# A change to a kernel

A Trainium2 kernel in raw Bass for eight cores. Each change is traced through the code before it is run; then its result is given, and at the end why.

## The inputs

From the reference program:

~~~python
D_MODEL = 1024
BATCH = 4
SEQ = 4096
DEPTH = 2
DEC_BATCH = 32
DEC_SEQ = 32
PAST_LEN = 4096
CHUNK = 64
N_MIXERS = 2
N_ATTN_LAYERS = (DEPTH + 1) // 2
N_GMLP_LAYERS = DEPTH // 2
HEAD_DIM = 64
N_HEADS = D_MODEL // HEAD_DIM
N_KV_HEADS = 4
GQA_GROUP = N_HEADS // N_KV_HEADS
WINDOW = 128
WIN_CHUNKS = WINDOW // CHUNK
QKV_DIM = (N_HEADS + 2 * N_KV_HEADS) * HEAD_DIM
GMLP_CHUNK = 128
GMLP_HALF = 3 * D_MODEL
GMLP_GROUPS = 8
GMLP_GROUP_DIM = GMLP_HALF // GMLP_GROUPS
D_FF = 4 * D_MODEL
PLE_DIM = 256
EPS = 1e-6
NEG_INF = -1e30
kernel_name = 'hybrid_swa_sink_gmlp_stream_step'
def setup_inputs(seed: int = 0) -> dict:
    key = jax.random.key(seed)
    ks = jax.random.split(key, 24)
    f32 = jnp.float32
    nrm = lambda k, shape, scale: jax.random.normal(k, shape, f32) * scale
    win_rows = min(WINDOW, PAST_LEN)
    return {
        'x_prompt': nrm(ks[0], (BATCH, SEQ, D_MODEL), 1.0),
        'x_sample': nrm(ks[1], (DEC_BATCH, DEC_SEQ, D_MODEL), 1.0),
        'p_prompt': nrm(ks[2], (DEPTH, BATCH, SEQ, PLE_DIM), 1.0),
        'p_sample': nrm(ks[3], (DEPTH, DEC_BATCH, DEC_SEQ, PLE_DIM), 1.0),
        'cache_k': nrm(ks[4], (N_ATTN_LAYERS, DEC_BATCH, win_rows, N_KV_HEADS, HEAD_DIM), 1.0),
        'cache_v': nrm(ks[5], (N_ATTN_LAYERS, DEC_BATCH, win_rows, N_KV_HEADS, HEAD_DIM), 1.0),
        'g_mix': 1.0 + nrm(ks[6], (DEPTH, D_MODEL), 0.05),
        'g_ffn': 1.0 + nrm(ks[7], (DEPTH, D_MODEL), 0.05),
        'g_ple': 1.0 + nrm(ks[8], (DEPTH, D_MODEL), 0.05),
        'attn_w_qkv': nrm(ks[9], (N_ATTN_LAYERS, D_MODEL, QKV_DIM), D_MODEL ** -0.5),
        'attn_q_norm': 1.0 + nrm(ks[10], (N_ATTN_LAYERS, HEAD_DIM), 0.05),
        'attn_k_norm': 1.0 + nrm(ks[11], (N_ATTN_LAYERS, HEAD_DIM), 0.05),
        'attn_sinks': nrm(ks[12], (N_ATTN_LAYERS, N_HEADS), 1.0),
        'attn_w_o': nrm(ks[13], (N_ATTN_LAYERS, N_HEADS * HEAD_DIM, D_MODEL), (N_HEADS * HEAD_DIM) ** -0.5),
        'gmlp_w_uv': nrm(ks[14], (N_GMLP_LAYERS, D_MODEL, 2 * GMLP_HALF), D_MODEL ** -0.5),
        'gmlp_v_norm': 1.0 + nrm(ks[15], (N_GMLP_LAYERS, GMLP_HALF), 0.05),
        'gmlp_w_s': nrm(ks[16], (N_GMLP_LAYERS, GMLP_GROUPS, GMLP_CHUNK, GMLP_CHUNK), 0.5 * GMLP_CHUNK ** -0.5),
        'gmlp_b_s': 1.0 + nrm(ks[17], (N_GMLP_LAYERS, GMLP_GROUPS, GMLP_CHUNK), 0.02),
        'gmlp_w_out': nrm(ks[18], (N_GMLP_LAYERS, GMLP_HALF, D_MODEL), GMLP_HALF ** -0.5),
        'ffn_w1': nrm(ks[19], (DEPTH, D_MODEL, D_FF), D_MODEL ** -0.5),
        'ffn_w2': nrm(ks[20], (DEPTH, D_FF, D_MODEL), D_FF ** -0.5),
        'ple_w_proj': nrm(ks[21], (DEPTH, PLE_DIM, D_MODEL), PLE_DIM ** -0.5),
        'ple_w_gate': nrm(ks[22], (DEPTH, D_MODEL, D_MODEL), D_MODEL ** -0.5),
    }
~~~

## The kernel

This version passes the check below. Parts that the changes do not touch are left out, as marked.

~~~python
from contextlib import ExitStack
import numpy as np
import concourse.bass as bass
import concourse.mybir as mybir
from concourse.bass_utils import run_bass_kernel_spmd
F32 = mybir.dt.float32
BF16 = mybir.dt.bfloat16
AF = mybir.ActivationFunctionType
ALU = mybir.AluOpType
AX = mybir.AxisListType
EPS = 1e-6
N_HEADS = 16
SLOPES = [2.0 ** (-8.0 * (h + 1) / N_HEADS) for h in range(N_HEADS)]
NEG = -32768.0
NST = 2
TPS = 8
TP = TPS * 128
TMAX = TP + 128
NTOK = NST * TP + 128
NWB = 6
SLOT = 4096
AW = 73728 // 2
CN_G = 0
CN_QK = 48
CN_QS = 50
CN_SINK = 58
CN_VG = 74
CN_N = 98
GCOL = {"n0": 0, "nh": 0, "gn": 8, "fn0": 16, "fn1": 24, "pn0": 32, "pn1": 40}
def groups_of(st):
    return [(0, 512), (512, 512)] + ([(TP, 128)] if st == NST - 1 else [])
def tiles_of(t0, n):
    return range(t0 // 128, (t0 + n) // 128)
def norm_tail(st, ph, gi):
    out = [("nm", st, ph, gi), ("rs", st, ph, gi)]
    if not ph.startswith("fn"):
        out += [("ap", st, ph, gi, c) for c in range(8)]
    return out
def merged(*parts):
    live = [[list(p), float(t), 0.0] for p, t in parts]
    out = []
    while live:
        s = min(live, key=lambda x: x[2] / x[1])
        if not s[0]:
            live.remove(s)
            continue
        steps, cost = s[0].pop(0)
        s[2] += cost
        out += steps
    return out
def flat(bundles):
    return [s for steps, _ in bundles for s in steps]
def qkv_bundles(st, gi, n, halo=False):
    out, wait = [], []
    chunks = [("kp", st, gi, p) for p in range(2)]
    tiles = [0] if halo else list(tiles_of(*groups_of(st)[gi]))
    cost = 8 * max(n, 128)
    for c in chunks:
        out.append(([c + (0,)] + wait + [c + (1,)], cost))
        wait = [("hb",) + c]
    for t in tiles:
        out.append(([("vp", st, gi, t)] + wait, 8 * 256))
        wait = []
    if not halo:
        for c in range(8):
            q = ("qp", st, gi, c)
            out.append(([q + (0,)] + wait + [q + (1,)], cost))
            wait = [("hb",) + q]
    out.append((wait, 0))
    return out
def rest_norm_bundles(st):
    out = []
    todo = ([("nh", "h")] if st == 0 else []) + [("n0", gi) for gi in range(1, len(groups_of(st)))]
    for ph, gi in todo:
        for c in range(8):
            out.append(([("sq", st, ph, gi, c)], 1024))
        out += [([], 1024), (norm_tail(st, ph, gi), 0)]
    return out
def attn_bundles(st, tiles):
    units = [(t, g) for t in tiles for g in range(4)]
    out = []
    for i in range(len(units) + 3):
        if i < len(units):
            for half in range(2):
                out.append(([("sc", st) + units[i] + (half,)], 1024))
        if 2 <= i < len(units) + 2:
            out.append(([("pv", st) + units[i - 2]], 1024))
        if i >= 3 and units[i - 3][1] == 3:
            out.append(([("tr", st, units[i - 3][0])], 1024))
    return out
def sample_bundles(st):
    out = []
    for g in range(4):
        for kt in range(5):
            out.append(([("ss", st, g, kt)], 1024))
        out.append(([("spv", st, g)], 2560))
    out.append(([("tr", st, TPS)], 1024))
    return out
def wo_bundles(st, gi, n):
    out = []
    for dc in range(8):
        steps = [("wo", st, gi, dc), ("cp", st, "fn0", gi, dc), ("sq", st, "fn0", gi, dc)]
        out.append((steps, 8 * max(n, 128)))
    out.append((norm_tail(st, "fn0", gi), 0))
    return out
def blocks8(kind, st, tag, ph, ng):
    seq = [(dc, gi) for dc in range(6) for gi in range(ng)] + [(dc, gi) for gi in range(ng) for dc in (6, 7)]
    out, wait = [], []
    for dc, gi in seq:
        out.append((kind, st) + tag + (dc, gi))
        out += wait
        if kind == "wx":
            out.append(("cp", st, ph, gi, dc))
        out.append(("sq", st, ph, gi, dc))
        wait = norm_tail(st, ph, gi) if dc == 7 else []
    return out, wait
def ffn_steps(st, l, wait):
    ng = len(groups_of(st))
    out = []
    for f in range(32):
        for gi in range(ng):
            out.append(("w1", st, l, f, gi))
            out += wait
            wait = []
    more, wait = blocks8("w2", st, (l,), "pn%d" % l, ng)
    return out + more, wait
def ple_bundles(st, l, gi, n, wait):
    out = []
    for dc in range(8):
        steps = [("pg", st, l, gi, dc)]
        if dc == 1 or (dc == 0 and n < 512):
            steps += wait
            wait = []
        if l == 0 and dc >= 1:
            steps.append(("sq", st, "gn", gi, dc - 1))
        out.append((steps, 10 * max(n, 128)))
    wait = []
    if l == 0:
        wait = [("sq", st, "gn", gi, 7)] + norm_tail(st, "gn", gi)
    return out, wait
def gmlp_steps(st, wait):
    grp = groups_of(st)
    ng = len(grp)
    out = []
    for gi in range(ng):
        for j in range(2):
            for i, t in enumerate(tiles_of(*grp[gi])):
                out.append(("vv", st, gi, j, t))
                if wait and i == 1:
                    out += wait
                    wait = []
    for j in range(2, 8):
        for gi in range(ng):
            out += [("vv", st, gi, j, t) for t in tiles_of(*grp[gi])]
    out += [("rv", st, gi) for gi in range(ng)]
    queue = []
    for g in range(8):
        for j in range(3):
            for gi in range(ng):
                out.append(("uu", st, g, j, gi))
                queue.append(("sp", st, g, j, gi))
                if len(queue) > 6:
                    out.append(queue.pop(0))
    out += queue
    more, wait = blocks8("wx", st, (), "fn1", ng)
    return out + more, wait
def stage_order(st):
    last = st == NST - 1
    grp = groups_of(st)
    ng = len(grp)
    out = [("begin", st)]
    if st == 0:
        for c in range(8):
            out.append(("sq", 0, "n0", 0, c))
        out += norm_tail(0, "n0", 0)
    out += merged((qkv_bundles(st, 0, 512), 65536 + 8192), (rest_norm_bundles(st), 9500 * (ng - 1)))
    if st == 0:
        out += flat(qkv_bundles(0, "h", 128, halo=True))
    rest = [b for gi in range(1, ng) for b in qkv_bundles(st, gi, grp[gi][1])]
    out += merged((attn_bundles(st, range(0, 4)), 58000), (rest, 74000 * (1.25 if last else 1)))
    out += merged((attn_bundles(st, range(4, 8)), 58000), (wo_bundles(st, 0, 512), 33000))
    if not last:
        out.append(("halo", st))
        out += flat(wo_bundles(st, 1, 512))[:-2]
    else:
        out += merged((sample_bundles(st), 31000), (wo_bundles(st, 1, 512), 33000))
        out += flat(wo_bundles(st, 2, 128))[:-2]
    steps, wait = ffn_steps(st, 0, norm_tail(st, "fn0", ng - 1))
    out += steps
    for gi in range(ng):
        bundles, wait = ple_bundles(st, 0, gi, grp[gi][1], wait)
        out += flat(bundles)
    steps, wait = gmlp_steps(st, wait)
    out += steps
    steps, wait = ffn_steps(st, 1, wait)
    out += steps
    for gi in range(ng):
        bundles, wait = ple_bundles(st, 1, gi, grp[gi][1], wait)
        if not last and gi == 1:
            pre = [([("sq", 1, "n0", 0, c)], 1500) for c in range(8)]
            pre.append((norm_tail(1, "n0", 0), 1500))
            out += merged((bundles, 41000), (pre, 24000))
        else:
            out += flat(bundles)
    return out
ORDER = [s for st in range(NST) for s in stage_order(st)]
class Count:
    def __init__(self):
        self.n = 0
        self.at = {}
    def mark(self, key):
        self.n += 1
        self.at[key] = self.n
    def __getitem__(self, key):
        return self.at[key]
WBLOCKS = []
# ... lines 217 to 226 left out
WIDX = {b: i for i, b in enumerate(WBLOCKS)}
def weights_of(s):
    k, st = s[0], s[1]
# ... lines 230 to 248 left out
BANK = {}
FULL = {}
STAT = Count()
SQ = Count()
RING = {}
RINGREL = {}
SU = Count()
ACCREL = {}
RS = Count()
AP = Count()
NA = Count()
RH = Count()
AD = Count()
ADREL = {}
HID = Count()
H = Count()
PU = {}
PUREL = {}
PR = Count()
US = Count()
SSQ = Count()
RVD = Count()
RVA = Count()
GN = Count()
VG = Count()
WLAST = {}
def tabulate():
# ... lines 276 to 278 left out
    def take(key, banks, name=None):
        name = name or tuple(banks)
        i = ring.get(name, 0)
        ring[name] = i + 1
        b = banks[i % len(banks)]
        used[b] += 1
        BANK[key] = (b, used[b])
        if key[0] not in ("rs", "hb"):
            filled[b] += 1
            FULL[key] = filled[b]
# ... lines 289 to 293 left out
    for s in ORDER:
        k, st = s[0], s[1]
        if k == "begin":
            pool = [0, 1, 2]
        elif k == "sq":
# ... lines 299 to 302 left out
            else:
                SU.mark(s)
                nring += 1
                RING[s] = nring
                RINGREL[nring] = s if s[4] < 7 else ("nm",) + s[1:4]
            if s[4] == 7 and region[1]:
                user[region] = s
        elif k == "cp":
            NA.mark(s)
        elif k == "nm":
            bank = 5 if s[2] == "nh" else 3 if s[2] == "fn0" else 3 + s[3]
            take(("rs",) + s[1:4], [bank])
            STAT.mark(s)
        elif k == "rs":
            RS.mark(s)
        elif k == "ap":
            AP.mark(s)
            user[2 if s[3] == "h" else s[3], False] = s
        elif k in ("kp", "qp"):
# ... lines 322 to 343 left out
        elif k in ("pv", "spv"):
# ... lines 345 to 397 left out
UKEY = {n: s[1:] for s, n in US.at.items()}
def build_program():
    nc = bass.Bass("TRN2", target_bir_lowering=False)
    def din(name, shape):
        return nc.dram_tensor(name, list(shape), F32, kind="ExternalInput").ap()
    def dout(name, shape):
        return nc.dram_tensor(name, list(shape), F32, kind="ExternalOutput").ap()
# ... lines 405 to 412 left out
    vgd = din("vgd", [3072])
# ... lines 414 to 416 left out
    cbias = din("cbias", [128, 9, 128])
# ... lines 418 to 433 left out
    gvs = dout("gvs", [128, 3072])
    es = ExitStack()
    def sem(name):
        return es.enter_context(nc.semaphore(name))
    def sb(name, shape, dt):
        return es.enter_context(nc.sbuf_tensor(name, list(shape), dt))
# ... lines 440 to 443 left out
    adr = [sb(f"ad{i}", [128, 512], F32) for i in range(3)]
    tp = sb("tp", [128, 512], F32)
    tph = [tp[:, 256 * i:256 * i + 256].bitcast(BF16) for i in range(2)]
    rs_t = sb("rstd", [128, TMAX], F32)
    bias4 = sb("bias4", [128, 9, 128], BF16)
# ... lines 449 to 462 left out
    rsv_t = sb("rsv", [128, 9], F32)
    wring = [sb(f"wr{i}", [128, SLOT], BF16) for i in range(NWB)]
    arena = sb("arena", [128, AW], BF16)
    pb = [es.enter_context(nc.psum_tensor(f"pb{i}", [128, 512], F32)) for i in range(8)]
    def carve(lo, shape, dt):
        n = int(np.prod(shape))
        if dt == F32:
            ap = arena[:, lo // 2:lo // 2 + 2 * n].bitcast(F32)
            assert lo + 4 * n <= 2 * AW
        else:
            ap = arena[:, lo // 2:lo // 2 + n]
            assert lo + 2 * n <= 2 * AW
        if len(shape) == 2:
            ap = ap.rearrange("p (a b) -> p a b", a=shape[0])
        elif len(shape) == 3:
            ap = ap.rearrange("p (a b c) -> p a b c", a=shape[0], b=shape[1])
        return ap
# ... lines 480 to 494 left out
    SLB = 9 * 384 * 2
    gvn = [carve((j + 1) * SLB, [9, 384], BF16) for j in range(8)]
    prd = [carve(g * SLB, [3, TMAX], BF16) for g in range(8)]
    gvall = carve(SLB, [8, 9 * 384], BF16)
    uring = [carve(9 * SLB + i * 1024, [512], BF16) for i in range(8)]
    vgr = [carve(9 * SLB + 8192 + i * 1536, [384], F32) for i in range(2)]
    full = [sem(f"full{b}") for b in range(8)]
    ev = [sem(f"evicted{b}") for b in range(8)]
    stat = sem("stat_mm")
    sqs = sem("square")
    sus = sem("square_summed")
    rss = sem("rstd_set")
    aps = sem("norm_applied")
    nas = sem("h_copied")
    rhs_ = sem("head_rstd")
# ... lines 510 to 523 left out
    vgs = sem("gv_out")
    nvst = sem("v_staged")
    kvi = sem("kv_cleared")
    wl = [sem(f"w_loaded{i}") for i in range(NWB)]
    xl = [[sem(f"x_loaded{gi}_{c}") for c in range(8)] for gi in range(3)]
# ... lines 529 to 531 left out
    cnl = sem("cn_loaded")
    hhl = sem("halo_x_loaded")
    bl = sem("bias_loaded")
    pl = sem("p_loaded")
    wsl = sem("spatial_loaded")
    kcl = sem("cache_loaded")
    vgl = [sem(f"vg_loaded{i}") for i in range(2)]
    gst = [sem(f"gv_stored{i}") for i in range(2)]
    outs = sem("small_stored")
    N_INI = 9
    def span_all(st):
        return TP + (128 if st == NST - 1 else 0)
    P_LOADS = {(0, 0): 16, (0, 1): 32, (1, 0): 48, (1, 1): 64}
    def xcount(st, gi):
        return 16 * (st + 1) if gi < 2 else 16
    def wslot(name, st):
        i = WIDX[name, st]
        return i % NWB, 16 * (i // NWB + 1)
    def wview(name, st, a, b):
        return wring[WIDX[name, st] % NWB][:, 0:a * b].rearrange("p (c f) -> p c f", c=a)
    def hview(s, c):
        _, st, ph, gi = s[:4]
        t0, n = (0, 128) if gi == "h" else groups_of(st)[gi]
        if ph == "nh":
            return hTh[:, c, :]
        if ph == "n0" and st == 1 and gi == 0:
            return xp[:, c, :]
        return hT[:, c, t0:t0 + n]
    def rsview(ph, gi, t0, n):
        return rs_t[:, TP:TP + 128] if ph == "nh" else rs_t[:, t0:t0 + n]
    def accview(st, ph, gi):
        if ph.startswith("pn"):
            return adr[gi][:] if gi < 2 else acc2
        t0, n = (TP, 128) if gi == "h" else groups_of(st)[gi]
        return rs_t[:, t0:t0 + n]
    def span(st, gi):
        return (0, 128) if gi == "h" else groups_of(st)[gi]
    def kjob(st, t, g):
        if t < 0:
            return ("kp", 0, "h", g // 2)
        return ("kp", st, next(i for i, x in enumerate(groups_of(st)) if t in tiles_of(*x)), g // 2)
    def vjob(st, t):
        if t < 0:
            return ("vp", 0, "h", 0)
        return ("vp", st, next(i for i, x in enumerate(groups_of(st)) if t in tiles_of(*x)), t)
    def gi_of(st, t):
        return next(i for i, x in enumerate(groups_of(st)) if t in tiles_of(*x))
    def kv_of(st, t, g):
        if t < 0:
            return khal[:, g, :], vhal[:, g, :]
        return kz[:, g, t * 128:(t + 1) * 128], va[:, t, g, :]
    def pe_program():
        pe = nc.tensor
        seen = set()
        def first(key):
            new = key not in seen
            seen.add(key)
            return new
        def weights(name, st, a, b):
            if first((name, st)):
                slot, value = wslot(name, st)
                pe.wait_ge(wl[slot], value)
            return wview(name, st, a, b)
        def bank(job):
            b, n = BANK[job]
            if n > 1:
                pe.wait_ge(ev[b], n - 1)
            return pb[b], full[b]
        def evicted(job):
            if first(("evicted", job)):
                b, n = BANK[job]
                pe.wait_ge(ev[b], n)
        def normed(st, ph, gi, c):
            if first(("ap", st, ph, gi, c)):
                pe.wait_ge(aps, AP["ap", st, ph, gi, c])
        def copied(st, ph, gi, c):
            if first(("cp", st, ph, gi, c)):
                pe.wait_ge(nas, NA["cp", st, ph, gi, c])
        pe.wait_ge(inis, N_INI)
        for s in ORDER:
            k, st = s[0], s[1]
            if k == "nm":
# ... lines 614 to 618 left out
                last = ("sq", st, ph, gi, 7)
                pe.wait_ge(sus, SU[last])
                pe.matmul(pb[b][:, 0:n], ones_d[:], sqr[(RING[last] - 1) % 3][:, 0:n], start=True, stop=True).then_inc(stat, 1)
            elif k in ("kp", "qp"):
                _, _, gi, c, half = s
# ... lines 624 to 651 left out
            elif k == "sc":
                _, _, t, g, half = s
                if st == 0 and t == 0:
                    if first("bias"):
                        pe.wait_ge(bl, 16)
                if first(("kv", st)):
                    pe.wait_ge(kvi, 3 * (st + 1))
# ... lines 659 to 808 left out
    def act_program():
        act = nc.scalar
        def square(key, src, n):
            i = RING[key]
            if i > 3:
                user = RINGREL[i - 3]
                if user[0] == "sq":
                    act.wait_ge(sus, SU[user])
                else:
                    act.wait_ge(stat, STAT[user])
            act.activation(sqr[(i - 1) % 3][:, 0:n], src, AF.Square).then_inc(sqs, 1)
        def ad_slot(key):
            i = AD[key]
            if i > 3:
                how, of = ADREL[i - 3]
                if how == "job":
                    b, n = BANK[of]
                    act.wait_ge(ev[b], n)
                elif how == "hid":
                    act.wait_ge(hids, HID[of])
                else:
                    act.wait_ge(hs, H[of])
            return adr[(i - 1) % 3]
# ... lines 832 to 834 left out
        for s in ORDER:
            k, st = s[0], s[1]
            if k == "sq":
# ... lines 838 to 843 left out
                elif ph == "n0":
                    act.wait_ge(xl[gi][c], xcount(st, gi))
                elif ph == "fn0":
                    b, use = BANK["wo", st, gi, c]
                    act.wait_ge(ev[b], use)
                elif ph == "fn1":
                    b, use = BANK["wx", st, c, gi]
                    act.wait_ge(ev[b], use)
                elif ph == "gn":
                    act.wait_ge(hs, H["pg", st, 0, gi, c])
                else:
                    act.wait_ge(hs, H["w2", st, int(ph[2]), c, gi])
                if c == 0:
                    if ph.startswith("pn"):
                        act.wait_ge(hids, HID["w1", st, int(ph[2]), 31, len(groups_of(st)) - 1])
                    user = ACCREL[s]
                    if user and user[0] == "ap":
                        act.wait_ge(aps, AP[user])
                    elif user and user[0] == "w2":
                        act.wait_ge(hs, H[user])
                    elif user:
# ... lines 865 to 875 left out
            elif k == "rs":
# ... lines 877 to 879 left out
                b, use = BANK[s]
                act.wait_ge(stat, STAT["nm", st, ph, gi])
                act.activation(r, pb[b][:, 0:n], AF.Ln, bias=epsb[:], scale=1.0).then_inc(ev[b], 1)
                act.wait_ge(ev[b], use)
                act.activation(r, r, AF.Exp, scale=(-1.0 if ph.startswith("fn") else -0.5)).then_inc(rss, 1)
            elif k in ("kp", "qp"):
                if s[4]:
                    b, _ = BANK[s[:4]]
                    n = span(st, s[2])[1]
                    act.wait_ge(full[b], FULL[s[:4]])
                    square(("hb",) + s[:4], pb[b][:, 0:n], n)
            elif k == "hb":
# ... lines 892 to 898 left out
            elif k == "vp":
                _, _, gi, t = s
                b, use = BANK[s]
                act.wait_ge(full[b], FULL[s])
                if gi != "h" and st == NST - 1 and t >= TPS - 1:
                    act.activation(stg[t - TPS + 1], pb[b][:, 0:256], AF.Copy).then_inc(nvst, 1)
                o = vhal[:, :, 0:64] if gi == "h" else va[:, t, :, 0:64]
                act.activation(o, pb[b][:, 0:256].rearrange("p (g d) -> p g d", g=4), AF.Copy).then_inc(ev[b], 1)
            elif k in ("sc", "ss"):
                b, use = BANK[s]
                slot, half = PU[s]
                if PUREL[s] is not None:
                    pvb, _ = BANK[PUREL[s]]
                    act.wait_ge(full[pvb], FULL[PUREL[s]])
                act.wait_ge(full[b], FULL[s])
                n = 256 if k == "sc" else 128
                for i in range(512 // n):
# ... lines 916 to 918 left out
            elif k == "w1":
                n = span(st, s[4])[1]
                b, use = BANK[s]
                r = ad_slot(s)
                act.wait_ge(full[b], FULL[s])
                act.activation(r[:, 0:n], pb[b][:, 0:n], AF.Relu).then_inc(ev[b], 1)
            elif k == "pg":
# ... lines 926 to 928 left out
                if s[3] == 0 and s[4] < 3 and (AD[s] - 1) % 3 < 2:
                    act.wait_ge(sus, SU["sq", st, "pn%d" % s[2], (AD[s] - 1) % 3, 7])
                act.wait_ge(full[b], FULL[s + ("g",)])
                act.activation(r[:, 0:n], pb[b][:, 0:n], AF.Sigmoid).then_inc(ev[b], 1)
            elif k == "vv":
                _, _, gi, j, t = s
                b, use = BANK[s]
                act.wait_ge(full[b], FULL[s])
                act.activation(gvn[j][:, t, :], pb[b][:, 0:384], AF.Gelu_apprx_tanh).then_inc(ev[b], 1)
            elif k == "rv":
                tl = tiles_of(*span(st, s[2]))
# ... lines 940 to 944 left out
            elif k == "uu":
# ... lines 946 to 948 left out
                if i > 8:
                    act.wait_ge(prs, PR[("sp",) + UKEY[i - 8]])
                act.wait_ge(full[b], FULL[s])
                act.activation(uring[(i - 1) % 8][:, 0:n], pb[b][:, 0:n], AF.Gelu_apprx_tanh).then_inc(ev[b], 1)
    def dve_program():
# ... lines 954 to 963 left out
        dve.wait_ge(pinis, 2)
        dve.tensor_copy(identb[:], adr[0][:, 0:128]).then_inc(inis, 1)
        dve.wait_ge(cnl, 16)
        dve.tensor_scalar(gq[:], cnt[:, CN_QS:CN_QS + 8], cnt[:, CN_QK:CN_QK + 1], None, ALU.mult).then_inc(inis, 1)
        dve.wait_ge(inis, N_INI)
        for s in ORDER:
# ... lines 970 to 979 left out
            elif k == "ap":
                _, _, ph, gi, c = s
                t0, n = span(st, gi)
                dve.wait_ge(rss, RS["rs", st, ph, gi])
                o = nTh[:, c, :] if ph == "nh" else nT[:, c, t0:t0 + n]
                g = GCOL[ph] + c
                dve.scalar_tensor_tensor(o, hview(s, c), cnt[:, g:g + 1], rsview(ph, gi, t0, n), ALU.mult, ALU.mult).then_inc(aps, 1)
            elif k == "hb":
                _, kind, sj, gi, p = s
# ... lines 989 to 993 left out
                if kind == "qp":
                    dve.scalar_tensor_tensor(qT[:, p, t0:t0 + n], x[:, 0:n], gq[:, p:p + 1], r[:, 0:n], ALU.mult, ALU.mult).then_inc(ev[b], 1)
                else:
                    if sj == NST - 1 and gi in (1, 2):
                        which, off = (1, 0) if gi == 2 else (0, n - 128)
                        dve.scalar_tensor_tensor(kf32[:, which, p, :], x[:, off:off + 128], cnt[:, CN_QK + 1:CN_QK + 2], r[:, off:off + 128], ALU.mult, ALU.mult).then_inc(kfs, 1)
                    for half in range(2):
                        lo, hi = 64 * half, 64 * half + 64
# ... lines 1002 to 1005 left out
            elif k in ("pv", "spv"):
# ... lines 1007 to 1011 left out
                if nrc == 0:
                    dve.wait_ge(esk, 1)
                dve.wait_ge(full[b], FULL[s])
                dve.tensor_tensor(rc[:], o3[:, :, 64], esink[:, 4 * g:4 * g + 4], ALU.add).then_inc(rcsem, 1)
                dve.wait_ge(rcsem, 2 * nrc + 1)
                dve.reciprocal(rc[:], rc[:]).then_inc(rcsem, 1)
                dve.wait_ge(rcsem, 2 * nrc + 2)
                dve.tensor_tensor(ot[:, g * 256:(g + 1) * 256].rearrange("p (h d) -> p h d", h=4), o3[:, :, 0:64], rc[:].unsqueeze(2).to_broadcast([128, 4, 64]), ALU.mult).then_inc(ev[b], 1)
                nrc += 1
            elif k == "tr":
                t = s[2]
                b, use = BANK[s]
                dve.wait_ge(full[b], FULL[s])
                dve.tensor_copy(qT[:, :, t * 128:(t + 1) * 128], pb[b][:].bitcast(BF16).rearrange("p (c q) -> p c q", c=8)).then_inc(ev[b], 1)
            elif k == "halo":
# ... lines 1027 to 1030 left out
                for i in range(2):
                    dve.tensor_tensor(WtT[:, i, :, :], wsf[:, i, :, :], trl.unsqueeze(1).to_broadcast([128, 8, 128]), ALU.mult).then_inc(setup2, 1)
            elif k in ("wo", "wx"):
                gi, dc = (s[2], s[3]) if k == "wo" else (s[3], s[2])
                t0, n = span(st, gi)
                b, use = BANK[s]
                dve.wait_ge(full[b], FULL[s])
                dve.tensor_tensor(hT[:, dc, t0:t0 + n], pb[b][:, 0:n], hT[:, dc, t0:t0 + n], ALU.add).then_inc(ev[b], 1)
            elif k == "w1":
                _, _, l, f, gi = s
                t0, n = span(st, gi)
                b, use = BANK[s]
                r = adr[(AD[s] - 1) % 3]
                if st == NST - 1 and l == 0 and f == 0:
                    dve.wait_ge(outs, 80)
                if st == NST - 1 and l == 1 and f == 0:
                    dve.wait_ge(gst[0], 64)
                    dve.wait_ge(gst[1], 64)
                if f == 0 and l == 0 and st == 0:
                    dve.wait_ge(setup2, 2)
                dve.wait_ge(ev[b], use)
                dve.tensor_tensor(hid[:, f, t0:t0 + n], r[:, 0:n], r[:, 0:n], ALU.mult).then_inc(hids, 1)
            elif k == "w2":
                _, _, l, dc, gi = s
                t0, n = span(st, gi)
                b, use = BANK[s]
                dve.wait_ge(rss, RS["rs", st, "fn%d" % l, gi])
                dve.wait_ge(full[b], FULL[s])
                if H[s] > 1:
                    dve.wait_ge(hs, H[s] - 1)
                dve.tensor_tensor(tp[:, 0:n], pb[b][:, 0:n], rs_t[:, t0:t0 + n], ALU.mult).then_inc(ev[b], 1)
                dve.wait_ge(ev[b], use)
                dve.tensor_tensor(hT[:, dc, t0:t0 + n], tp[:, 0:n], hT[:, dc, t0:t0 + n], ALU.add).then_inc(hs, 1)
            elif k == "pg":
# ... lines 1065 to 1069 left out
                dve.wait_ge(ev[bg], useg)
                dve.tensor_tensor(r[:, 0:n], pb[b][:, 0:n], r[:, 0:n], ALU.mult).then_inc(ev[b], 1)
                dve.wait_ge(ev[b], use)
                dve.tensor_tensor(hT[:, dc, t0:t0 + n], hT[:, dc, t0:t0 + n], r[:, 0:n], ALU.add).then_inc(hs, 1)
            elif k == "vv":
# ... lines 1075 to 1079 left out
                x = gvn[j][:, t, :]
                dve.scalar_tensor_tensor(tph[SSQ[s] % 2][:, 0:384], x, 1.0, x, ALU.mult, ALU.mult, accum_out=ssq_t[:, t * 8 + j:t * 8 + j + 1]).then_inc(ssqs, 1)
            elif k == "rv":
                tl = tiles_of(*span(st, s[2]))
                gi = s[2]
                for t in tl:
                    dve.wait_ge(ssqs, SSQ["vv", st, gi, 7, t])
                    dve.reduce_sum(rsv_t[:, t:t + 1], ssq_t[:, t * 8:(t + 1) * 8], axis=AX.X).then_inc(rvd, 1)
                dve.wait_ge(rva, RVA[s + ("exp",)])
                for t in tl:
                    if t == TPS:
                        for j in range(8):
                            dve.wait_ge(vgl[j % 2], 16 * (j // 2 + 1))
                            dve.scalar_tensor_tensor(vgr[j % 2], gvn[j][:, t, :], rsv_t[:, t:t + 1], vgr[j % 2], ALU.mult, ALU.mult).then_inc(vgs, 1)
                        dve.wait_ge(vgs, 8)
                    v = gvall[:, :, t * 384:(t + 1) * 384]
                    dve.tensor_scalar(v, v, rsv_t[:, t:t + 1], None, ALU.mult).then_inc(gns, 1)
            elif k == "sp":
                _, _, g, j, gi = s
                t0, n = span(st, gi)
                cc = 3 * g + j
                b, use = BANK[s]
                if PR[s] > 2:
                    dve.wait_ge(prs, PR[s] - 2)
                dve.wait_ge(full[b], FULL[s])
                sg = tph[PR[s] % 2]
                i = 32 if gi == 2 else 128
                x = pb[b][:, 0:n].rearrange("p (t i) -> p t i", i=i)
                bias = bbc[:, g * 128:g * 128 + i].unsqueeze(1).to_broadcast([128, n // i, i])
                dve.scalar_tensor_tensor(sg[:, 0:n].rearrange("p (t i) -> p t i", i=i), x, cnt[:, CN_VG + cc:CN_VG + cc + 1], bias, ALU.mult, ALU.add).then_inc(ev[b], 1)
                dve.wait_ge(ev[b], use)
                ub, un = BANK[("uu",) + s[1:]]
                dve.wait_ge(ev[ub], un)
                u = uring[(US[("uu",) + s[1:]] - 1) % 8]
                dve.tensor_tensor(prd[g][:, j, t0:t0 + n], u[:, 0:n], sg[:, 0:n], ALU.mult).then_inc(prs, 1)
    def pool_program():
        pool = nc.gpsimd
        pool.memset(adr[0][:, 0:128], 0.0).then_inc(pinis, 1)
        pool.wait_ge(pinis, 1)
        pool.affine_select(out=adr[0][:, 0:128], in_=adr[0][:, 0:128], pattern=[[-1, 128]], compare_op=ALU.not_equal, fill=1.0, base=0, channel_multiplier=1).then_inc(pinis, 1)
        source = {"wkv": w_kv, "wq0": w_q[0], "wq1": w_q[1], "wo0": w_o[0], "wo1": w_o[1]}
        for j in range(8):
            source.update({"v%d" % j: w_v[j], "u%d" % j: w_u[j], "x%d" % j: w_x[j]})
            for l in range(2):
                source.update({"a%d%d" % (l, j): w_1[l, j], "b%d%d" % (l, j): w_2[l, j]})
        for l in range(2):
            source.update({"p%d" % l: w_p[l], "g%d0" % l: w_g[l, 0], "g%d1" % l: w_g[l, 1]})
        def load_p(st, l):
            n = span_all(st)
            pool.dma_start(out=pT[:, :, 0:n], in_=pTd[l, :, :, st * TP:st * TP + n]).then_inc(pl, 16)
        def load_block(i):
            name, st = WBLOCKS[i]
            src = source[name]
            if i >= NWB:
                gone = WBLOCKS[i - NWB]
                b, _ = BANK[WLAST[gone]]
                pool.wait_ge(full[b], FULL[WLAST[gone]])
                if gone == ("g01", 0):
                    load_p(0, 1)
                elif gone == ("g11", 0):
                    load_p(1, 0)
                    pool.dma_start(out=kcz, in_=ckz.rearrange("p b g k -> p b (g k)")).then_inc(kcl, 16)
                    pool.wait_ge(kvi, 7)
                    for b4 in range(4):
                        pool.dma_start(out=vca[:, b4, :, 0:64], in_=cvv[:, b4, :, :]).then_inc(kcl, 16)
                elif gone == ("g01", 1):
                    load_p(1, 1)
            a, f = src.shape[1], src.shape[2]
            pool.dma_start(out=wview(name, st, a, f), in_=src).then_inc(wl[i % NWB], 16)
        for i in range(NWB):
            load_block(i)
        pool.dma_start(out=bias4[:], in_=cbias).then_inc(bl, 16)
        load_p(0, 0)
        after = {}
        for i in range(NWB, len(WBLOCKS)):
            job = WLAST[WBLOCKS[i - NWB]]
            after.setdefault(job[:-1] if job[0] == "pg" else job, []).append(i)
        for s in ORDER:
            if s[0] == "sq" and s[4] > 0:
                _, st, ph, gi, c = s
                n = span(st, gi)[1]
                x = sqr[(RING[s] - 1) % 3][:, 0:n]
                pool.wait_ge(sqs, SQ[s])
                if c > 1:
                    pool.wait_ge(sus, SU["sq", st, ph, gi, c - 1])
                pool.tensor_tensor(x if c == 7 else accview(st, ph, gi), accview(st, ph, gi), x, ALU.add).then_inc(sus, 1)
            job = s[:4] if s[0] == "qp" and s[4] else s
            for i in after.pop(job, []):
                load_block(i)
        assert not after
    def sp_program():
        sp = nc.sync
        def load_x(st, gi, c):
            t0, n = groups_of(1)[gi]
            sp.dma_start(out=hT[:, c, t0:t0 + n], in_=xT[:, c, st * TP + t0:st * TP + t0 + n]).then_inc(xl[gi][c], 16)
        sp.dma_start(out=cnt[:], in_=cn).then_inc(cnl, 16)
        for c in range(8):
            load_x(0, 0, c)
        sp.dma_start(out=hTh, in_=xhT).then_inc(hhl, 16)
        for c in range(8):
            load_x(0, 1, c)
        sp.dma_start(out=wsf, in_=wsT.rearrange("s p g i -> p s g i")).then_inc(wsl, 16)
        sp.dma_start(out=trl, in_=trilT).then_inc(wsl, 16)
        sp.dma_start(out=bbc[:], in_=bsd.partition_broadcast(128)).then_inc(wsl, 16)
        sp.dma_start(out=nks0, in_=ck[:, 32:128, :]).then_inc(outs, 16)
        sp.dma_start(out=nvs0, in_=cv[:, 32:128, :]).then_inc(outs, 16)
        for c in range(8):
            load_x(1, 2, c)
        for s in ORDER:
            k, st = s[0], s[1]
            if k == "vp" and s[2] != "h" and st == NST - 1 and s[3] >= TPS - 1:
                i = s[3] - TPS + 1
                sp.wait_ge(nvst, i + 1)
                sp.dma_start(out=nvs1 if i else nvp, in_=stg[i]).then_inc(outs, 16)
            elif k == "hb" and s[1:] == ("kp", NST - 1, 2, 1):
                sp.wait_ge(kfs, 4)
                sp.dma_start(out=nkT, in_=kf32).then_inc(outs, 16)
            elif k == "rv" and s[2] == 2:
                for j in range(10):
                    if j >= 2:
                        sp.wait_ge(vgs, j - 1)
                        sp.dma_start(out=gvs[:, (j - 2) * 384:(j - 1) * 384], in_=vgr[j % 2]).then_inc(gst[j % 2], 16)
                    if j < 8:
                        if j >= 2:
                            sp.wait_ge(gst[j % 2], 16 * (j // 2))
                        else:
                            b, _ = BANK["vv", st, 0, 0, 0]
                            sp.wait_ge(full[b], FULL["vv", st, 0, 0, 0])
                        sp.dma_start(out=vgr[j % 2], in_=vgd[j * 384:(j + 1) * 384].partition_broadcast(128)).then_inc(vgl[j % 2], 16)
            elif k == "w2" and s == ("w2", 0, 1, 7, 1):
                sp.wait_ge(hs, H[s])
                for c in range(8):
                    sp.dma_start(out=xp[:, c, :], in_=xT[:, c, TP:TP + 512]).then_inc(xpl[c], 16)
            elif k == "pg" and s[2] == 1:
                _, _, _, gi, dc = s
                t0, n = span(st, gi)
                sp.wait_ge(hs, H[s])
                sp.dma_start(out=yT[:, dc, st * TP + t0:st * TP + t0 + n], in_=hT[:, dc, t0:t0 + n]).then_inc(ys[gi][dc] if gi < 2 else ys2, 16)
                if st == 0 and dc == 7:
                    for c in range(8):
                        sp.wait_ge(ys[gi][c], 16)
                        load_x(1, gi, c)
        for gi in range(2):
            for c in range(8):
                sp.wait_ge(ys[gi][c], 32)
        sp.wait_ge(ys2, 128)
        sp.wait_ge(outs, 80)
        for i in range(2):
            sp.wait_ge(gst[i], 64)
    sp_program()
    pool_program()
    act_program()
    dve_program()
    pe_program()
    es.close()
# ... lines 1235 to 1243 left out
    cbias = np.stack([prev, own, prev0, own, s_own] + sc, axis=1).astype(np.float32)
# ... lines 1245 to 1250 left out
_PROG = {}
def make_in_maps(inp, n_cores):
# ... lines 1253 to 1257 left out
    def kblocks(w, cols):
        k, n = w.shape
        return np.ascontiguousarray(w.reshape(k // 128, 128, n // cols, cols).transpose(2, 1, 0, 3))
# ... lines 1261 to 1271 left out
    qk = np.stack([np.tile(f(inp["attn_q_norm"])[0], 2), np.tile(f(inp["attn_k_norm"])[0], 2)], 1)
    shared = dict(
        vgd=f(inp["gmlp_v_norm"])[0], wsT=wsT, bsd=f(inp["gmlp_b_s"])[0].reshape(-1),
# ... lines 1275 to 1313 left out
    gvs = np.zeros((1, 4 * n_cores, 32, 3072), np.float32)
# ... lines 1315 to 1329 left out
        gvs[0, s] = r["gvs"].reshape(4, 32, 3072)
    return (y_prompt, y_sample, nkp, nvp, nks, nvs, gvs)
def kernel(**inputs):
    n_cores = 8
    if "p" not in _PROG:
        _PROG["p"] = build_program()
    nc = _PROG["p"]
    in_maps = make_in_maps(inputs, n_cores)
    res = run_bass_kernel_spmd(nc, in_maps, core_ids=list(range(n_cores)))
    return assemble(res.results, n_cores)
~~~

## The check

Each version is built for the chip and then run in the instruction-level simulator with its race detector on. The run must end, and the outputs must be finite and agree with the reference within bounds. A version can fail by a data race, a semaphore race, a deadlock, NaN or inf, wrong values, a read of memory that it has not written, or a refusal by the build. The simulator fills memory that was never written with NaN and refuses most reads of bytes that still belong to an earlier tile.

## Change 1, to the kernel above

~~~diff
--- before.py
+++ after.py
@@ -31,11 +31,16 @@
     return [(0, 512), (512, 512)] + ([(TP, 128)] if st == NST - 1 else [])
 def tiles_of(t0, n):
     return range(t0 // 128, (t0 + n) // 128)
-def norm_tail(st, ph, gi):
-    out = [("nm", st, ph, gi), ("rs", st, ph, gi)]
+def norm_tail(st, ph, gi, lag=0):
+    out = [[] for _ in range(lag)] + [[("nm", st, ph, gi), ("rs", st, ph, gi)]]
     if not ph.startswith("fn"):
-        out += [("ap", st, ph, gi, c) for c in range(8)]
+        out += [[("ap", st, ph, gi, c), ("ap", st, ph, gi, c + 1)] for c in range(0, 8, 2)]
     return out
+def unslot(slots):
+    return [s for slot in slots for s in slot]
+def pairwise(x, y):
+    n = max(len(x), len(y))
+    return [(x[i] if i < len(x) else []) + (y[i] if i < len(y) else []) for i in range(n)]
 def merged(*parts):
     live = [[list(p), float(t), 0.0] for p, t in parts]
     out = []
@@ -68,14 +73,9 @@
             wait = [("hb",) + q]
     out.append((wait, 0))
     return out
-def rest_norm_bundles(st):
-    out = []
-    todo = ([("nh", "h")] if st == 0 else []) + [("n0", gi) for gi in range(1, len(groups_of(st)))]
-    for ph, gi in todo:
-        for c in range(8):
-            out.append(([("sq", st, ph, gi, c)], 1024))
-        out += [([], 1024), (norm_tail(st, ph, gi), 0)]
-    return out
+def rest_norm_bundles(st, ph, gi):
+    out = [([("sq", st, ph, gi, c)], 1024) for c in range(8)]
+    return out + [([], 2048)] + [(slot, 512) for slot in norm_tail(st, ph, gi)]
 def attn_bundles(st, tiles):
     units = [(t, g) for t in tiles for g in range(4)]
     out = []
@@ -96,13 +96,14 @@
         out.append(([("spv", st, g)], 2560))
     out.append(([("tr", st, TPS)], 1024))
     return out
-def wo_bundles(st, gi, n):
+def wo_bundles(st, gi, n, wait=()):
     out = []
     for dc in range(8):
         steps = [("wo", st, gi, dc), ("cp", st, "fn0", gi, dc), ("sq", st, "fn0", gi, dc)]
+        if dc == 1:
+            steps += wait
         out.append((steps, 8 * max(n, 128)))
-    out.append((norm_tail(st, "fn0", gi), 0))
-    return out
+    return out, unslot(norm_tail(st, "fn0", gi))
 def blocks8(kind, st, tag, ph, ng):
     seq = [(dc, gi) for dc in range(6) for gi in range(ng)] + [(dc, gi) for gi in range(ng) for dc in (6, 7)]
     out, wait = [], []
@@ -112,31 +113,34 @@
         if kind == "wx":
             out.append(("cp", st, ph, gi, dc))
         out.append(("sq", st, ph, gi, dc))
-        wait = norm_tail(st, ph, gi) if dc == 7 else []
-    return out, wait
+        wait = unslot(norm_tail(st, ph, gi)) if dc == 7 and gi == 0 else []
+    return out, [norm_tail(st, ph, gi, gi if ng == 3 else 1) for gi in range(1, ng)]
 def ffn_steps(st, l, wait):
     ng = len(groups_of(st))
     out = []
     for f in range(32):
         for gi in range(ng):
             out.append(("w1", st, l, f, gi))
-            out += wait
-            wait = []
-    more, wait = blocks8("w2", st, (l,), "pn%d" % l, ng)
-    return out + more, wait
+            out += wait.pop(0) if wait else []
+    more, tails = blocks8("w2", st, (l,), "pn%d" % l, ng)
+    return out + more, tails
 def ple_bundles(st, l, gi, n, wait):
     out = []
     for dc in range(8):
         steps = [("pg", st, l, gi, dc)]
-        if dc == 1 or (dc == 0 and n < 512):
-            steps += wait
-            wait = []
+        steps += wait.pop(0) if wait else []
         if l == 0 and dc >= 1:
             steps.append(("sq", st, "gn", gi, dc - 1))
+        if dc == 7:
+            steps += unslot(wait)
         out.append((steps, 10 * max(n, 128)))
-    wait = []
-    if l == 0:
-        wait = [("sq", st, "gn", gi, 7)] + norm_tail(st, "gn", gi)
+    return out, [[("sq", st, "gn", gi, 7)], []] + norm_tail(st, "gn", gi) if l == 0 else []
+def gate_bundles(st, l, tails):
+    grp = groups_of(st)
+    out, wait = [], []
+    for gi in range(len(grp)):
+        bundles, wait = ple_bundles(st, l, gi, grp[gi][1], pairwise(tails[gi] if gi < len(tails) else [], wait))
+        out += [list(steps) for steps, _ in bundles]
     return out, wait
 def gmlp_steps(st, wait):
     grp = groups_of(st)
@@ -144,15 +148,16 @@
     out = []
     for gi in range(ng):
         for j in range(2):
-            for i, t in enumerate(tiles_of(*grp[gi])):
+            for t in tiles_of(*grp[gi]):
                 out.append(("vv", st, gi, j, t))
-                if wait and i == 1:
-                    out += wait
-                    wait = []
+                out += wait.pop(0) if wait else []
+    order = [2, 0, 1] if ng == 3 else [0, 1]
     for j in range(2, 8):
-        for gi in range(ng):
+        for gi in order:
             out += [("vv", st, gi, j, t) for t in tiles_of(*grp[gi])]
-    out += [("rv", st, gi) for gi in range(ng)]
+            if j == 7 and gi == 2:
+                out.append(("rv", st, gi))
+    out += [("rv", st, gi) for gi in range(2)]
     queue = []
     for g in range(8):
         for j in range(3):
@@ -162,47 +167,54 @@
                 if len(queue) > 6:
                     out.append(queue.pop(0))
     out += queue
-    more, wait = blocks8("wx", st, (), "fn1", ng)
-    return out + more, wait
+    more, tails = blocks8("wx", st, (), "fn1", ng)
+    return out + more, unslot_pairs(tails)
+def unslot_pairs(tails):
+    wait = []
+    for t in tails:
+        wait = pairwise(wait, t)
+    return wait
 def stage_order(st):
     last = st == NST - 1
     grp = groups_of(st)
     ng = len(grp)
     out = [("begin", st)]
     if st == 0:
-        for c in range(8):
-            out.append(("sq", 0, "n0", 0, c))
-        out += norm_tail(0, "n0", 0)
-    out += merged((qkv_bundles(st, 0, 512), 65536 + 8192), (rest_norm_bundles(st), 9500 * (ng - 1)))
-    if st == 0:
+        out += [("sq", 0, "n0", 0, c) for c in range(8)]
+        out += unslot(norm_tail(0, "n0", 0))
+        out += merged((qkv_bundles(0, 0, 512), 40960), (rest_norm_bundles(0, "nh", "h"), 12800))
         out += flat(qkv_bundles(0, "h", 128, halo=True))
-    rest = [b for gi in range(1, ng) for b in qkv_bundles(st, gi, grp[gi][1])]
+    else:
+        out += flat(qkv_bundles(st, 0, 512))
+    rest = []
+    for gi in range(1, ng):
+        rest += rest_norm_bundles(st, "n0", gi) + qkv_bundles(st, gi, grp[gi][1])
     out += merged((attn_bundles(st, range(0, 4)), 58000), (rest, 74000 * (1.25 if last else 1)))
-    out += merged((attn_bundles(st, range(4, 8)), 58000), (wo_bundles(st, 0, 512), 33000))
+    wo, wait = wo_bundles(st, 0, 512)
+    out += merged((attn_bundles(st, range(4, 8)), 58000), (wo, 33000))
+    wo, wait = wo_bundles(st, 1, 512, wait)
     if not last:
         out.append(("halo", st))
-        out += flat(wo_bundles(st, 1, 512))[:-2]
+        out += flat(wo)
     else:
-        out += merged((sample_bundles(st), 31000), (wo_bundles(st, 1, 512), 33000))
-        out += flat(wo_bundles(st, 2, 128))[:-2]
-    steps, wait = ffn_steps(st, 0, norm_tail(st, "fn0", ng - 1))
+        out += merged((sample_bundles(st), 31000), (wo, 33000))
+        wo, wait = wo_bundles(st, 2, 128, wait)
+        out += flat(wo)
+    steps, tails = ffn_steps(st, 0, [[], wait])
     out += steps
-    for gi in range(ng):
-        bundles, wait = ple_bundles(st, 0, gi, grp[gi][1], wait)
-        out += flat(bundles)
+    gates, wait = gate_bundles(st, 0, tails)
+    out += unslot(gates)
     steps, wait = gmlp_steps(st, wait)
     out += steps
-    steps, wait = ffn_steps(st, 1, wait)
+    steps, tails = ffn_steps(st, 1, wait)
     out += steps
-    for gi in range(ng):
-        bundles, wait = ple_bundles(st, 1, gi, grp[gi][1], wait)
-        if not last and gi == 1:
-            pre = [([("sq", 1, "n0", 0, c)], 1500) for c in range(8)]
-            pre.append((norm_tail(1, "n0", 0), 1500))
-            out += merged((bundles, 41000), (pre, 24000))
-        else:
-            out += flat(bundles)
-    return out
+    gates, _ = gate_bundles(st, 1, tails)
+    if not last:
+        for c in range(8):
+            gates[4 + c].append(("sq", 1, "n0", 0, c))
+        for i, slot in enumerate(norm_tail(1, "n0", 0)):
+            gates[(13, 14, 14, 15, 15)[i]] += slot
+    return out + unslot(gates)
 ORDER = [s for st in range(NST) for s in stage_order(st)]
 class Count:
     def __init__(self):
@@ -310,7 +322,7 @@
         elif k == "cp":
             NA.mark(s)
         elif k == "nm":
-            bank = 5 if s[2] == "nh" else 3 if s[2] == "fn0" else 3 + s[3]
+            bank = 5 if s[2] == "nh" else 3 if s[2] in ("n0", "fn0") else 3 + s[3]
             take(("rs",) + s[1:4], [bank])
             STAT.mark(s)
         elif k == "rs":
@@ -498,6 +510,7 @@
     gvall = carve(SLB, [8, 9 * 384], BF16)
     uring = [carve(9 * SLB + i * 1024, [512], BF16) for i in range(8)]
     vgr = [carve(9 * SLB + 8192 + i * 1536, [384], F32) for i in range(2)]
+    vgr += [a[:, 0:384] for a in adr] + [rs_t[:, 384 * i:384 * i + 384] for i in range(3)]
     full = [sem(f"full{b}") for b in range(8)]
     ev = [sem(f"evicted{b}") for b in range(8)]
     stat = sem("stat_mm")
@@ -535,8 +548,8 @@
     pl = sem("p_loaded")
     wsl = sem("spatial_loaded")
     kcl = sem("cache_loaded")
-    vgl = [sem(f"vg_loaded{i}") for i in range(2)]
-    gst = [sem(f"gv_stored{i}") for i in range(2)]
+    vgl = sem("vg_loaded")
+    gst = sem("gv_stored")
     outs = sem("small_stored")
     N_INI = 9
     def span_all(st):
@@ -854,6 +867,8 @@
                 else:
                     act.wait_ge(hs, H["w2", st, int(ph[2]), c, gi])
                 if c == 0:
+                    if ph == "fn1" and st == NST - 1:
+                        act.wait_ge(gst, 128)
                     if ph.startswith("pn"):
                         act.wait_ge(hids, HID["w1", st, int(ph[2]), 31, len(groups_of(st)) - 1])
                     user = ACCREL[s]
@@ -1044,8 +1059,7 @@
                 if st == NST - 1 and l == 0 and f == 0:
                     dve.wait_ge(outs, 80)
                 if st == NST - 1 and l == 1 and f == 0:
-                    dve.wait_ge(gst[0], 64)
-                    dve.wait_ge(gst[1], 64)
+                    dve.wait_ge(gst, 128)
                 if f == 0 and l == 0 and st == 0:
                     dve.wait_ge(setup2, 2)
                 dve.wait_ge(ev[b], use)
@@ -1088,9 +1102,9 @@
                 dve.wait_ge(rva, RVA[s + ("exp",)])
                 for t in tl:
                     if t == TPS:
+                        dve.wait_ge(vgl, 128)
                         for j in range(8):
-                            dve.wait_ge(vgl[j % 2], 16 * (j // 2 + 1))
-                            dve.scalar_tensor_tensor(vgr[j % 2], gvn[j][:, t, :], rsv_t[:, t:t + 1], vgr[j % 2], ALU.mult, ALU.mult).then_inc(vgs, 1)
+                            dve.scalar_tensor_tensor(vgr[j], gvn[j][:, t, :], rsv_t[:, t:t + 1], vgr[j], ALU.mult, ALU.mult).then_inc(vgs, 1)
                         dve.wait_ge(vgs, 8)
                     v = gvall[:, :, t * 384:(t + 1) * 384]
                     dve.tensor_scalar(v, v, rsv_t[:, t:t + 1], None, ALU.mult).then_inc(gns, 1)
@@ -1145,11 +1159,18 @@
                 elif gone == ("g01", 1):
                     load_p(1, 1)
             a, f = src.shape[1], src.shape[2]
+            if i == 0:
+                for c in range(4):
+                    pool.wait_ge(xl[0][c], 16)
+            if i == 3:
+                pool.dma_start(out=bias4[:], in_=cbias).then_inc(bl, 16)
+                for c in range(8):
+                    pool.wait_ge(xl[1][c], 16)
             pool.dma_start(out=wview(name, st, a, f), in_=src).then_inc(wl[i % NWB], 16)
+            if i == NWB - 1:
+                load_p(0, 0)
         for i in range(NWB):
             load_block(i)
-        pool.dma_start(out=bias4[:], in_=cbias).then_inc(bl, 16)
-        load_p(0, 0)
         after = {}
         for i in range(NWB, len(WBLOCKS)):
             job = WLAST[WBLOCKS[i - NWB]]
@@ -1175,9 +1196,13 @@
         sp.dma_start(out=cnt[:], in_=cn).then_inc(cnl, 16)
         for c in range(8):
             load_x(0, 0, c)
+        sp.wait_ge(wl[WIDX["wq0", 0]], 16)
         sp.dma_start(out=hTh, in_=xhT).then_inc(hhl, 16)
+        sp.wait_ge(wl[WIDX["wq1", 0]], 16)
         for c in range(8):
             load_x(0, 1, c)
+        for c in range(8):
+            sp.wait_ge(xl[1][c], 16)
         sp.dma_start(out=wsf, in_=wsT.rearrange("s p g i -> p s g i")).then_inc(wsl, 16)
         sp.dma_start(out=trl, in_=trilT).then_inc(wsl, 16)
         sp.dma_start(out=bbc[:], in_=bsd.partition_broadcast(128)).then_inc(wsl, 16)
@@ -1195,17 +1220,13 @@
                 sp.wait_ge(kfs, 4)
                 sp.dma_start(out=nkT, in_=kf32).then_inc(outs, 16)
             elif k == "rv" and s[2] == 2:
-                for j in range(10):
-                    if j >= 2:
-                        sp.wait_ge(vgs, j - 1)
-                        sp.dma_start(out=gvs[:, (j - 2) * 384:(j - 1) * 384], in_=vgr[j % 2]).then_inc(gst[j % 2], 16)
-                    if j < 8:
-                        if j >= 2:
-                            sp.wait_ge(gst[j % 2], 16 * (j // 2))
-                        else:
-                            b, _ = BANK["vv", st, 0, 0, 0]
-                            sp.wait_ge(full[b], FULL["vv", st, 0, 0, 0])
-                        sp.dma_start(out=vgr[j % 2], in_=vgd[j * 384:(j + 1) * 384].partition_broadcast(128)).then_inc(vgl[j % 2], 16)
+                for j in range(8):
+                    sp.wait_ge(vgs, j + 1)
+                    sp.dma_start(out=gvs[:, j * 384:(j + 1) * 384], in_=vgr[j]).then_inc(gst, 16)
+            elif k == "vv" and s == ("vv", NST - 1, 0, 2, 0):
+                sp.wait_ge(aps, AP["ap", st, "gn", 2, 7])
+                for j in range(8):
+                    sp.dma_start(out=vgr[j], in_=vgd[j * 384:(j + 1) * 384].partition_broadcast(128)).then_inc(vgl, 16)
             elif k == "w2" and s == ("w2", 0, 1, 7, 1):
                 sp.wait_ge(hs, H[s])
                 for c in range(8):
@@ -1224,8 +1245,7 @@
                 sp.wait_ge(ys[gi][c], 32)
         sp.wait_ge(ys2, 128)
         sp.wait_ge(outs, 80)
-        for i in range(2):
-            sp.wait_ge(gst[i], 64)
+        sp.wait_ge(gst, 128)
     sp_program()
     pool_program()
     act_program()
~~~

### Trace

1. The hunks in diff order.
- `norm_tail` returns slots, with `lag` empty slots in front. `unslot` and `pairwise` are new helpers.
- `rest_norm_bundles` takes one (ph, gi). `wo_bundles` takes a `wait` and returns its tail separately.
- `blocks8`, `ffn_steps`, `ple_bundles` and the new `gate_bundles` move the steps nm, rs, ap. This touches the `sqr` ring (3 slots), `stat`, `rss` and `aps`.
- `gmlp_steps` puts group 2 first for j >= 2 and `rv` 2 early. `stage_order` reassembles everything.
- The `n0` statistic moves to bank 3.
- `vgr` grows to 8 views, over `adr` and `rs_t`. `vgl` and `gst` become single semaphores.
- ACT waits `gst` 128 before the `fn1` squares; the DVE waits change to match.
- Pool orders the first weight loads by `xl`, and SP orders the x loads by `wl`.
- SP loads all eight `vgr` at `("vv", 1, 0, 2, 0)` and stores them at `rv` 2.

2. Startup: can Pool and SP wait on each other for ever? Pool's block 0 waits `xl[0][0..3]`, which SP issues with no earlier wait. SP then waits `wl[WIDX["wq0", 0]]` and `wl[WIDX["wq1", 0]]`. Pool's block 3 waits `xl[1][c]`, which SP issues after both. There is no cycle as long as wq0 and wq1 have an index below 3. The lines filling `WBLOCKS` are left out, so that condition cannot be read here.

3. `vgr` views: `a[:, 0:384]` fits adr's 512 columns, and `rs_t[:, 768:1152]` ends exactly at TMAX = 1152. Could the loads overwrite something still in use? SP waits `AP["ap", st, "gn", 2, 7]`. That ap waits `rss`, behind which stand the `gn` squares and their `hs` waits, up to `H["pg", 1, 0, 2, 7]`. So the last reads of adr by gate jobs and of `rs_t` by the `gn` aps are over. Carved slots 0 and 1 lie in the arena at 62208 + 8192 to 73472 bytes, below 73728, and the w2 reads of that arena precede the same gate jobs.

4. The counts: eight loads add 16 each, and `dve.wait_ge(vgl, 128)` asks for all of them, so a partial count cannot satisfy it. `gst` reaches 128 in the same way. The next writers of the `rs_t` and adr bytes are the `fn1` c == 0 square into `rs_t` and the w1 Relu into adr. Both follow `act.wait_ge(gst, 128)` in the ACT stream. The Trainium skill's DMA page says only the full increment means that all data has landed, and the totals here are full ones.

5. `gmlp_steps`: `wait` for `gn` 2 has 2 + 5 = 7 slots, and group 0 with j = 0, 1 offers 8 vv steps, so all are emitted before any vv of group 2. `("vv", 1, 0, 2, 0)` exists in ORDER. `("rv", 1, 2)` follows the j = 7 vv of group 2. The tabulation of rv is left out; the printed DVE waits are keyed by name.

6. Tails of `pn`. `blocks8` now returns `[norm_tail(st, ph, gi, gi if ng == 3 else 1) for gi in range(1, ng)]`. For st = 1, ng = 3:
- `tails[0]` is group 1 with lag 1.
- `tails[1]` is group 2 with lag 2.

`gate_bundles` takes `tails[gi]` while issuing the pg jobs of group gi. The tail of group 1 is therefore spread over the gates of group 0, with nm after dc = 1. The tail of group 2 is spread over the gates of group 1: two empty slots, then nm after `("pg", 1, 0, 1, 2)`. In the old code that nm came after dc = 1 of group 0. Is anything between the two places dependent on it?

7. The ring. `square` executes `user = RINGREL[i - 3]` and, for a c = 7 entry, `act.wait_ge(stat, STAT[user])` with user = ("nm", st, ph, gi). Number the entries at the end of w2, l = 0, st = 1, where `blocks8` ends with (6,0), (7,0), (6,1), (7,1), (6,2), (7,2):
- sq pn0 group 1 c 7: R-2
- sq pn0 group 2 c 6: R-1
- sq pn0 group 2 c 7: R, with RINGREL[R] = ("nm", 1, "pn0", 2).

Then come the gates of group 0 with `("sq", st, "gn", gi, dc - 1)`:
- dc = 1: nm of pn0 group 1 is popped, then sq gn 0 c 0. The c = 0 square goes to the accumulator; the branch is left out, but Pool adds only for `s[4] > 0`. A ring entry for it would only bring the problem forward.
- dc = 2: c 1 is R+1, needing R-2. That nm was issued at dc = 1, so it passes.
- dc = 3: c 2 is R+2, needing `sus` of R-1, which passes.
- dc = 4: c 3 is R+3, needing `stat` at STAT["nm", 1, "pn0", 2].

ACT thus stops after the sigmoid of pg (0, dc 4), until PE issues that nm.

8. Can PE reach the nm without ACT? Before it, ORDER holds pg (0,5), (0,6), (0,7), (1,0), (1,1), (1,2). Each has two PSUM jobs: `s + ("g",)`, evicted after the Sigmoid, and `s + ("p",)`, evicted by DVE after `dve.wait_ge(ev[bg], useg)`. Each has n = 512 fp32, which is 2 KiB, a whole bank. Six gates are 12 fills over at most 8 banks. PE's `bank` does `pe.wait_ge(ev[b], n - 1)`, so some bank needs an eviction that only the blocked sigmoid of (0,5) or a later one leads to. The choice of banks inside `tabulate` is left out, but the pigeonhole count does not depend on it.

9. Might another route release ACT? `stat` is incremented only by PE's nm matmuls, and its values follow ORDER. The next nm after that of pn0 group 1 is the very one waited for, since `pairwise` puts the pn0 tail ahead of the `gn` 0 tail in the same slot. ACT cannot step past the wait: the skill's PSUM page calls the ScalarE queue strict FIFO. DVE then waits for ACT's Sigmoid eviction, PE for the evicted bank, and ACT for PE. The cycle is closed.

10. Do the other stages share the fault?
- st = 0 has ng = 2: the group 1 tail is popped at dc = 1 of group 0, before any ring entry needs it.
- l = 1 of st = 0: sq n0 c 7 sits at `gates[11]` and its nm at `gates[13]`, with no ring entry between.
- `fn1` pairs its tails into the first w1 steps, where no square is issued.
- `wo_bundles` issues the previous nm after c = 1, one ring entry later.
- l = 1 of st = 1 issues no `gn` squares.

So the stop occurs once, in stage 1, layer 0.

11. Weighing: the shared `vgr` storage and the single semaphores are ordered by the `gst` and `aps` waits. The ring wait at sq gn 0 c 3 is unsatisfiable on every schedule, because it follows from program order alone. Forecast: the run halts in the first ple of the second stage, with ACT, PE and DVE waiting on each other.

Verdict before the run: it deadlocks (chance of passing: 4 in 100).

### Result

The version deadlocked.

~~~text
DeadlockException: Deadlock detected!
simulate(): machine quiescent with 5 timeline(s) still parked — deadlock:
  Core 0: ACT waits for PE, PE waits for ACT.
  Core 0: ACT is stuck at I-4036 (EventSemaphore, just before kernel.py:832): stat_mm (Sem116) is 73 and must be >= 74. PE I-18407 (Matmult, kernel.py:634) would add 1, but comes 55 instructions after I-18352, where PE is stuck; 9 more instructions would add to it.
  Core 0: PE is stuck at I-18352 (EventSemaphore, just before kernel.py:782): evicted0 (Sem108) is 143 and must be >= 144. ACT I-4052 (Activation, kernel.py:947) would add 1, but comes 16 instructions after I-4036, where ACT is stuck; 89 more instructions would add to it.
  Core 0: SP is stuck at I-163 (EventSemaphore, just before kernel.py:1229): norm_applied (Sem120) is 110 and must be >= 144. DVE I-7494 (TensorScalarPtr, kernel.py:1001) would add 1, but comes 5 instructions after I-7489, where DVE is stuck; 57 more instructions would add to it.
  Core 0: PL is stuck at I-909 (EventSemaphore, just before kernel.py:1186): square (Sem117) is 231 and must be >= 232. ACT I-4037 (Activation, kernel.py:832) would add 1, but comes 1 instruction after I-4036, where ACT is stuck; 68 more instructions would add to it.
  Core 0: DVE is stuck at I-7489 (EventSemaphore, just before kernel.py:1085): evicted1 (Sem109) is 143 and must be >= 144. ACT I-4040 (Activation, kernel.py:947) would add 1, but comes 4 instructions after I-4036, where ACT is stuck; 88 more instructions would add to it.
~~~

## Trying a fix

Steps 7 and 8 found this. `stat_mm` 73 of 74 on ACT is the wait for `("nm", 1, "pn0", 2)`; `evicted0` 143 of 144 on PE goes back to the missing sigmoid. The group 2 tail must start during group 0's gates, before `sq gn 0 3`; its lag of two slots suffices.

~~~diff
--- before.py
+++ after.py
@@ -138,7 +138,7 @@
 def gate_bundles(st, l, tails):
     grp = groups_of(st)
-    out, wait = [], []
+    out, wait = [], unslot_pairs(tails)
     for gi in range(len(grp)):
-        bundles, wait = ple_bundles(st, l, gi, grp[gi][1], pairwise(tails[gi] if gi < len(tails) else [], wait))
+        bundles, wait = ple_bundles(st, l, gi, grp[gi][1], wait)
         out += [list(steps) for steps, _ in bundles]
     return out, wait
~~~

Group 1's `nm` follows gate 1 of group 0 and group 2's follows gate 2, while the square that needs the latter comes at gate 4. The seven paired slots fit the eight gates, and the tables are rebuilt from `ORDER`. Stage 0 has one tail and keeps its order. What remains is risk that the stop hid: the new `vgr` views and the early `rv` of group 2 have not run yet, and some of their waits are left out. Chance of passing: 77 in 100.

The patched version passed the check.

The check passed, so startup, the eight `vgr` views, the single semaphores and the early `rv` of group 2 ran to the end, though no run tested them alone; the patched version was not run on a chip. The patch cures the order. It gives up spreading group 2's tail over group 1's gates, for the aps and in layer 1 too, where no "gn" square needs it. Parts of `tabulate` and of the engine programs are left out, so for the waits in them only the passing run speaks.

## Why change 1 failed

A ring slot may be reused only when the step that frees it comes earlier in the shared order, or can be reached without the engine that waits. The rule comes from the code: `RINGREL` ties a c 7 entry to its nm. Before the change, `ple_bundles` put the last tail after dc 1 of group 0, ahead of every "gn" square. A chip would hang too: the waits are in the program, and the PSUM page calls the ScalarE queue strict FIFO.

The trace in hindsight. The right cause was reached. Step 7 decided it, with steps 8 and 9 closing the cycle through PE.

Step 9 is false where it says "`stat` is incremented only by PE's nm matmuls": the awaited nm is the 22nd, yet the awaited value is 74, so 52 counts come from elsewhere, likely one for each kp and qp job (22 in stage 0, 30 in stage 1). No such job remains, so the conclusion holds.

Step 7 left open whether c 0 takes a ring slot. `square` reached 231 and lacks 232, which is c 3 (22 × 8 + 52 + 4); had c 0 taken a slot, ACT would have stopped at c 2. Step 2's condition on the left-out `WBLOCKS` is settled, since the run got past startup. Step 8 needed no bank choice from the left-out `tabulate`. Steps 3 to 5, on code that the first run never reached, agree with the pass of the patched version.

To carry over. When a step that frees a ring slot is moved later in a shared issue order, number the ring entries issued before its new place. If one reuses that slot, check whether the freeing engine can get there without the engine that waits.
